# A change to a kernel

A Trainium2 kernel in Tile. Each change is traced through the code before it is run; then its result is given, and at the end why.

## The inputs

From the reference program:

~~~python
D_MODEL = 2048
BATCH = 1
SEQ = 256
DEPTH = 2
HEAD_DIM = 64
N_Q_HEADS = 16
N_KV_HEADS = 4
GQA_GROUP = N_Q_HEADS // N_KV_HEADS
ATTN_WIDTH = N_Q_HEADS * HEAD_DIM
KV_WIDTH = N_KV_HEADS * HEAD_DIM
WINDOW = 128
BLOCK = 128
SSM_WIDTH = D_MODEL // 2
SSM_GROUP_CH = 16
SSM_GROUPS = SSM_WIDTH // SSM_GROUP_CH
SSM_STATE = 64
DT_MIN = 1e-3
DT_MAX = 1e-1
D_FF = -(-8 * D_MODEL // (3 * 256)) * 256
OFF_Q = 0
OFF_K = OFF_Q + ATTN_WIDTH
OFF_V = OFF_K + KV_WIDTH
OFF_U = OFF_V + KV_WIDTH
OFF_G = OFF_U + SSM_WIDTH
IN_WIDTH = OFF_G + 2 * D_MODEL
RMS_EPS = 1e-6
kernel_name = "hybrid_swa_sink_s5_gated_block"
~~~

The reference program's inputs, by name, type and shape:

~~~text
x: float32 [1, 256, 2048]
norm_mix_g: float32 [2, 2048]
w_in: float32 [2, 2048, 6656]
gate_bias: float32 [2, 4096]
q_norm_g: float32 [2, 64]
k_norm_g: float32 [2, 64]
attn_sinks: float32 [2, 16]
ssm_lambda_re: float32 [2, 64, 64]
ssm_lambda_im: float32 [2, 64, 64]
ssm_log_dt: float32 [2, 64]
ssm_b_re: float32 [2, 64, 64, 16]
ssm_b_im: float32 [2, 64, 64, 16]
ssm_c_re: float32 [2, 64, 16, 64]
ssm_c_im: float32 [2, 64, 16, 64]
ssm_d: float32 [2, 1024]
ssm_glu_w: float32 [2, 1024, 1024]
ssm_glu_b: float32 [2, 1024]
w_attn_branch: float32 [2, 1024, 2048]
w_ssm_branch: float32 [2, 1024, 2048]
w_out: float32 [2, 2048, 2048]
norm_ffn_g: float32 [2, 2048]
w_ffn_in: float32 [2, 2048, 11264]
w_ffn_out: float32 [2, 5632, 2048]
~~~

## The kernel

This version passes the check below.

~~~python
import math
from contextlib import ExitStack
import numpy as np
import concourse.bass as bass
import concourse.tile as tile
from concourse import mybir
from concourse.masks import make_identity
F32 = mybir.dt.float32
F32R = mybir.dt.float32r
I32 = mybir.dt.int32
AF = mybir.ActivationFunctionType
ALU = mybir.AluOpType
AX = mybir.AxisListType
PSUM = bass.MemoryType.PSUM
P = 128
T = 256
D = 2048
L = 2
KT = D // P
DFF = 5632
FT = DFF // P
EPS = 1e-6
MASKED = -1e30
MAGIC = 12582912.0
CSLICE = 8
PARAMS = (
    ("norm_mix_g", 32),
    ("lam_re", 64),
    ("lam_im", 64),
    ("log_dt", 64),
    ("norm_ffn_g", 32),
    ("gate_bias", 64),
    ("glu_b", 16),
    ("d_skip", 16),
    ("qk_g", 4),
    ("sinks", 32),
)
FPARTS = (16, 16, 12)
DK = 4
SK = 4
class Weights:
    LOADS, PARTS = 4, 4
    def __init__(self, nc, pool):
        self.nc = nc
        self.pool = pool
        self.pieces = []
        self.raw = {}
        self.ready = {}
        self.n_loaded = 0
        self.n_split = 0
    def add(self, src, k0, k1):
        first = len(self.pieces)
        self.pieces += [src[:, k : min(k + SK, k1), :] for k in range(k0, k1, SK)]
        return range(first, len(self.pieces))
    def load(self, upto):
        while self.n_loaded <= min(upto, len(self.pieces) - 1):
            i = self.n_loaded
            src = self.pieces[i]
            w = self.pool.tile([P, SK, 256], F32, name=f"w32_{i}", tag="w32", bufs=self.LOADS)
            self.nc.sync.dma_start(w[:, : src.shape[1], :], src)
            self.raw[i] = (w, src.shape[1])
            self.n_loaded += 1
    def split(self, upto):
        nc = self.nc
        while self.n_split <= min(upto, len(self.pieces) - 1):
            i = self.n_split
            self.load(i)
            w, m = self.raw.pop(i)
            hi = self.pool.tile([P, SK, 256], F32R, name=f"whi_{i}", tag="whi", bufs=self.PARTS)
            lo = self.pool.tile([P, SK, 256], F32R, name=f"wlo_{i}", tag="wlo", bufs=self.PARTS)
            nc.scalar.copy(hi[:, :m, :], w[:, :m, :])
            nc.vector.tensor_sub(lo[:, :m, :], w[:, :m, :], hi[:, :m, :].bitcast(F32))
            self.ready[i] = (hi, lo, m)
            self.n_split += 1
    def get(self, i):
        self.split(i + self.PARTS - 2)
        self.load(i + self.PARTS - 2 + self.LOADS)
        return self.ready.pop(i)
class Clock:
    def __init__(self):
        self.now = 0
        self.jobs = {}
    def later(self, n, fn, *args):
        self.jobs.setdefault(self.now + max(n, 1), []).append((fn, args))
    def stages(self, n, gen, step=1):
        def go():
            if next(gen, "end") != "end":
                self.later(step, go)
        self.later(n, go)
    def tick(self):
        self.now += 1
        for fn, args in self.jobs.pop(self.now, []):
            fn(*args)
    def flush(self):
        while self.jobs:
            self.tick()
def build(ctx, tc, a, out):
    nc = tc.nc
    v, s, g, pe = nc.vector, nc.scalar, nc.gpsimd, nc.tensor
    ctx.enter_context(tc.manual_schedule())
    cst = ctx.enter_context(tc.tile_pool(name="cst", bufs=1))
    wp = ctx.enter_context(tc.tile_pool(name="wp", bufs=2))
    big = ctx.enter_context(tc.tile_pool(name="big", bufs=1))
    tmp = ctx.enter_context(tc.tile_pool(name="tmp", bufs=1))
    accp = ctx.enter_context(tc.tile_pool(name="accp", bufs=2, space=PSUM))
    auxp = ctx.enter_context(tc.tile_pool(name="auxp", bufs=4, space=PSUM))
    drp = ctx.enter_context(tc.tile_pool(name="drp", bufs=1, space=bass.MemoryType.DRAM))
    uid = [0]
    def nm(x):
        uid[0] += 1
        return f"{x}_{uid[0]}"
    def p8(x, shape, dt=F32):
        return big.tile(shape, dt, name=nm(x), tag="p8", bufs=8)
    def p32(x, shape, dt=F32):
        return big.tile(shape, dt, name=nm(x), tag="p32", bufs=2)
    def t2(x, shape=None, dt=F32):
        return tmp.tile(shape or [P, 2, T], dt, name=nm(x), tag="t2", bufs=7)
    def aux(x, shape=None):
        return auxp.tile(shape or [P, 512], F32, name=nm(x), tag="aux", bufs=4)
    ck = Clock()
    later, stages = ck.later, ck.stages
    W = Weights(nc, wp)
    plan = {}
    w_in, w_glu, w_ab, w_sb, w_o, w_fi, w_fo = (a[n] for n in ("w_in", "w_glu", "w_ab", "w_sb", "w_out", "w_fi", "w_fo"))
    def want(key, src, k0=0, k1=None):
        plan[key] = W.add(src, k0, src.shape[1] if k1 is None else k1)
    for l in range(L):
        for i in (6, 7, 8, 9, 4, 5, 0, 1, 2, 3, *range(10, 18)):
            want((l, "in", i), w_in[l, i])
        for i in range(8):
            want((l, "ab", i), w_ab[l, i])
        for i in range(18, 26):
            want((l, "in", i), w_in[l, i])
        for i in range(4):
            want((l, "glu", i), w_glu[l, i])
        for i in range(8):
            want((l, "sb", i), w_sb[l, i])
        for i in range(8):
            want((l, "o", i), w_o[l, i])
        f0 = 0
        for part, nf in enumerate(FPARTS):
            for i in range(f0 // 2, (f0 + nf) // 2):
                want((l, "fg", i), w_fi[l, i])
                want((l, "fu", i), w_fi[l, 22 + i])
            for i in range(8):
                want((l, "fo", part, i), w_fo[l, i], f0, f0 + nf)
            f0 += nf
    x_dram = a["x"].rearrange("(k p) t -> p k t", p=P)
    xs = [p8("x", [P, 8, T]) for _ in range(2)]
    for i in range(8):
        nc.sync.dma_start(xs[i // 4][:, 2 * (i % 4) : 2 * (i % 4) + 2, :], x_dram[:, 2 * i : 2 * i + 2, :])
        if i % 2 == 0:
            W.load(i // 2)
    ones = cst.tile([P, P], F32, name="ones")
    g.memset(ones, 1.0 / D)
    eps = cst.tile([P, 1], F32, name="eps")
    g.memset(eps, EPS)
    NC = L * 32
    params = cst.tile([P, sum(n for _, n in PARAMS)], F32, name="params")
    s.dma_start(params, a["params"])
    par, c0 = {}, 0
    for name, n in PARAMS:
        par[name] = params[:, c0 : c0 + n]
        c0 += n
    lam_r, lam_i, ldt, sinks = (par[n] for n in ("lam_re", "lam_im", "log_dt", "sinks"))
    g_mix, g_ffn, gate_b, glu_b, d_skip, qkg = (
        par[n].rearrange("p (l k) -> p l k", l=L) for n in ("norm_mix_g", "norm_ffn_g", "gate_bias", "glu_b", "d_skip", "qk_g")
    )
    ident = cst.tile([P, P], F32, name="ident")
    make_identity(nc, ident)
    blk = cst.tile([P, P], F32, name="blk")
    g.memset(blk, 0.0)
    g.memset(blk[0:64, 0:64], 1.0 / 64)
    g.memset(blk[64:128, 64:128], 1.0 / 64)
    ndist = cst.tile([P, 3, P], F32, name="ndist")
    for k, base in ((0, 0), (1, -P), (2, 0)):
        nd = ndist[:, k, :]
        g.iota(nd, pattern=[[1, P]], base=base, channel_multiplier=-1, allow_small_or_imprecise_dtypes=True)
        if base == 0:
            g.affine_select(out=nd, in_=nd, compare_op=ALU.is_ge, fill=MASKED, base=0, pattern=[[-1, P]], channel_multiplier=1)
        else:
            g.affine_select(out=nd, in_=nd, compare_op=ALU.is_gt, fill=MASKED, base=0, pattern=[[1, P]], channel_multiplier=-1)
    def slab(key, rhs, wide):
        ps = accp.tile([P, 2, 512], F32, name=nm("acc"), tag="acc", bufs=2)
        pieces = plan[key]
        k = 0
        for i in pieces:
            hi, lo, m = W.get(i)
            for j in range(m):
                x = rhs(k)
                end = i == pieces[-1] and j == m - 1
                for t in range(2):
                    wh, wl = (w[:, j, t * P : t * P + P] for w in (hi, lo))
                    if wide:
                        mm = [(ps[:, t, :], wh, x.rearrange("p a t -> p (a t)")), (ps[:, t, T:], wl, x[:, 0, :])]
                        if k > 0:
                            mm.reverse()
                    else:
                        mm = [(ps[:, t, :T], wh, x[:, 0, :]), (ps[:, t, :T], wh, x[:, 1, :]), (ps[:, t, :T], wl, x[:, 0, :])]
                    for n, (o, w, r) in enumerate(mm):
                        pe.matmul(o, w, r, start=k == 0 and n == 0, stop=end and n == len(mm) - 1, skip_group_check=True)
                k += 1
            ck.tick()
        return ps
    def joined(ps, x="j"):
        t = t2(x)
        v.tensor_reduce(t, ps.rearrange("p s (a t) -> p s t a", a=2), axis=AX.X, op=ALU.add)
        return t
    def over(r):
        return r.unsqueeze(1).to_broadcast([P, 2, T])
    def split(hi, lo, src):
        s.copy(hi, src)
        v.tensor_sub(lo, src, hi.bitcast(F32))
    table = [None]
    def tables(name):
        if table[0] != name:
            s.preload_act_table_set(name)
            table[0] = name
    def sigmoid(o, i, **kw):
        tables("sigmoid_and_others")
        s.activation(o, i, AF.Sigmoid, **kw)
    def rsqrt(y, ps, shape):
        tables("natural_log_exp_and_others")
        y0 = t2("rs0", shape)
        s.activation(y0, ps, AF.Ln, bias=eps[:, 0:1])
        s.activation(y0, y0, AF.Exp, scale=-0.5)
        e = t2("rs1", shape)
        v.scalar_tensor_tensor(e, ps, EPS, y0, ALU.add, ALU.mult)
        v.scalar_tensor_tensor(e, e, -0.5, y0, ALU.mult, ALU.mult)
        v.scalar_tensor_tensor(y, e, 1.5, y0, ALU.add, ALU.mult)
    class Norm:
        def __init__(self, gain, first=False):
            self.gain = gain
            self.first = first
            self.h = p32("h", [P, KT, 2, T], F32R)
            self.acc = tmp.tile([P, 2, T], F32, name=nm("ssq"), tag="ssq", bufs=1)
            self.r = tmp.tile([P, T], F32, name=nm("rms"), tag="rms", bufs=2)
        def feed(self, i, x):
            for r in range(2):
                k = 2 * i + r
                gk = self.gain[:, k : k + 1]
                hi, lo = self.h[:, k, 0, :], self.h[:, k, 1, :]
                s.activation(hi, x[:, r, :], AF.Copy, scale=gk)
                v.scalar_tensor_tensor(lo, x[:, r, :], gk, hi.bitcast(F32), ALU.mult, ALU.subtract)
            q = self.acc if i == 0 else t2("sq")
            e = g if self.first else v
            s.activation(q, x, AF.Square)
            if i > 0:
                e.tensor_add(self.acc, self.acc, q)
        def finish(self):
            ps = aux("ms")[:, :T]
            for r in range(2):
                pe.matmul(ps, ones, self.acc[:, r, :], start=r == 0, stop=r == 1)
            rsqrt(self.r, ps, [P, T])
        def rhs(self, k):
            return self.h[:, k, :, :]
    norm = Norm(g_mix[:, 0], first=True)
    W.split(0)
    for i in range(8):
        norm.feed(i, xs[i // 4][:, 2 * (i % 4) : 2 * (i % 4) + 2, :])
        if i % 4 == 1:
            W.split(i // 4 + 1)
    pmask = cst.tile([P, 2], F32, name="pmask")
    def vexp(dst, x, w):
        n, r, q = w
        v.tensor_scalar(dst, x, -103.9, 88.7, ALU.max, ALU.min)
        yield
        v.tensor_scalar(n, dst, math.log2(math.e), MAGIC, ALU.mult, ALU.add)
        yield
        v.tensor_scalar_sub(n, n, MAGIC)
        yield
        v.scalar_tensor_tensor(r, n, -0.693359375, dst, ALU.mult, ALU.add)
        yield
        v.scalar_tensor_tensor(r, n, 2.12194440e-4, r, ALU.mult, ALU.add)
        yield
        v.tensor_scalar_mul(q, r, 1.9875691500e-4)
        yield
        for c in (1.3981999507e-3, 8.3334519073e-3, 4.1665795894e-2, 1.6666665459e-1, 5.0000001201e-1):
            v.scalar_tensor_tensor(q, q, c, r, ALU.add, ALU.mult)
            yield
        v.scalar_tensor_tensor(q, q, 1.0, r, ALU.add, ALU.mult)
        yield
        v.tensor_scalar_add(dst, q, 1.0)
        yield
        half = r
        v.tensor_scalar(half, n, 0.5, MAGIC, ALU.mult, ALU.add)
        yield
        v.tensor_scalar_sub(half, half, MAGIC)
        yield
        v.tensor_sub(n, n, half)
        yield
        for m in (half, n):
            v.tensor_scalar(m, m, 127.0, 8388608.0, ALU.add, ALU.mult)
            yield
            v.tensor_copy(q.bitcast(I32), m)
            yield
            v.tensor_mul(dst, dst, q)
            yield
    def vsincos(sn, cs, x, w):
        n, r, z, q, m = w
        v.tensor_scalar(n, x, 2.0 / math.pi, MAGIC, ALU.mult, ALU.add)
        yield
        v.tensor_scalar_sub(n, n, MAGIC)
        yield
        v.scalar_tensor_tensor(r, n, -1.5703125, x, ALU.mult, ALU.add)
        yield
        v.scalar_tensor_tensor(r, n, -4.837512969970703125e-4, r, ALU.mult, ALU.add)
        yield
        v.scalar_tensor_tensor(r, n, -7.54978995489188216e-8, r, ALU.mult, ALU.add)
        yield
        v.tensor_mul(z, r, r)
        yield
        v.tensor_scalar_mul(q, z, -1.9515295891e-4)
        yield
        v.scalar_tensor_tensor(q, q, 8.3321608736e-3, z, ALU.add, ALU.mult)
        yield
        v.scalar_tensor_tensor(q, q, -1.6666654611e-1, z, ALU.add, ALU.mult)
        yield
        v.tensor_mul(q, q, r)
        yield
        v.tensor_add(sn, q, r)
        yield
        v.tensor_scalar_mul(q, z, 2.443315711809948e-5)
        yield
        v.scalar_tensor_tensor(q, q, -1.388731625493765e-3, z, ALU.add, ALU.mult)
        yield
        v.scalar_tensor_tensor(q, q, 4.166664568298827e-2, z, ALU.add, ALU.mult)
        yield
        v.scalar_tensor_tensor(q, q, -0.5, z, ALU.add, ALU.mult)
        yield
        v.tensor_scalar_add(cs, q, 1.0)
        yield
        h, b = r, z
        v.tensor_scalar(h, n, 0.5, -0.25, ALU.mult, ALU.add)
        yield
        v.tensor_scalar_add(h, h, MAGIC)
        yield
        v.tensor_scalar_sub(h, h, MAGIC)
        yield
        v.scalar_tensor_tensor(m, h, -2.0, n, ALU.mult, ALU.add)
        yield
        v.tensor_scalar(b, h, 0.5, -0.25, ALU.mult, ALU.add)
        yield
        v.tensor_scalar_add(b, b, MAGIC)
        yield
        v.tensor_scalar_sub(b, b, MAGIC)
        yield
        v.scalar_tensor_tensor(b, b, -2.0, h, ALU.mult, ALU.add)
        yield
        v.tensor_scalar(b, b, -2.0, 1.0, ALU.mult, ALU.add)
        yield
        om = n
        v.tensor_scalar(om, m, -1.0, 1.0, ALU.mult, ALU.add)
        yield
        v.tensor_mul(h, sn, om)
        yield
        v.tensor_mul(q, cs, m)
        yield
        v.tensor_mul(sn, sn, m)
        yield
        v.tensor_mul(cs, cs, om)
        yield
        v.tensor_sub(cs, cs, sn)
        yield
        v.tensor_add(sn, h, q)
        yield
        v.tensor_mul(cs, cs, b)
        yield
        v.tensor_mul(sn, sn, b)
        yield
    qg = cst.tile([P, L], F32, name="qg")
    a_r, a_i, f_r, f_i, n_ai = (cst.tile([P, NC], F32, name=x) for x in ("a_r", "a_i", "f_r", "f_i", "n_ai"))
    scan_c = cst.tile([P, L, 2, 2, 32], F32, name="scan_c")
    def coefficients():
        v.tensor_reduce(pmask, ident.rearrange("p (q g h) -> p g q h", g=2, h=16), axis=AX.XY, op=ALU.add)
        v.tensor_scalar_mul(qg, qkg[:, :, 0], 0.125)
        ww = p8("cw", [P, 11, NC])
        w = [ww[:, i, :] for i in range(8)]
        dt, mag, th = (ww[:, i, :] for i in range(8, 11))
        yield from vexp(dt, ldt, w[:3])
        v.tensor_mul(mag, lam_r, dt)
        v.tensor_mul(th, lam_i, dt)
        chains = [vexp(mag, mag, w[:3]), vsincos(a_i, a_r, th, w[3:8])]
        while chains:
            chains = [c for c in chains if next(c, "end") != "end"]
            yield
        den, p, q, ar1, p2, q2 = w[:6]
        v.tensor_mul(a_r, a_r, mag)
        v.tensor_mul(a_i, a_i, mag)
        v.tensor_mul(den, lam_r, lam_r)
        v.tensor_scalar_sub(ar1, a_r, 1.0)
        v.tensor_mul(p2, lam_i, lam_i)
        yield
        v.tensor_mul(p, ar1, lam_r)
        v.tensor_mul(q, a_i, lam_i)
        v.tensor_add(den, den, p2)
        v.tensor_mul(p2, a_i, lam_r)
        v.tensor_mul(q2, ar1, lam_i)
        yield
        v.tensor_add(f_r, p, q)
        v.reciprocal(p, den)
        v.tensor_sub(f_i, p2, q2)
        yield
        v.tensor_mul(f_r, f_r, p)
        v.tensor_mul(f_i, f_i, p)
        v.tensor_mul(p, a_r, a_r)
        v.tensor_mul(q, a_i, a_i)
        v.tensor_mul(q2, a_r, a_i)
        yield
        v.tensor_sub(p, p, q)
        v.tensor_scalar_mul(n_ai, a_i, -1.0)
        v.tensor_scalar_mul(q2, q2, 2.0)
        for l in range(L):
            f = slice(32 * l, 32 * l + 32)
            yield
            v.tensor_copy(scan_c[:, l, 0, 0, :], p[:, f])
            v.tensor_copy(scan_c[:, l, 1, 1, :], p[:, f])
            v.tensor_copy(scan_c[:, l, 1, 0, :], q2[:, f])
            v.tensor_scalar_mul(scan_c[:, l, 0, 1, :], q2[:, f], -1.0)
    def sliced(gen, n):
        for i, _ in enumerate(gen):
            if i % n == n - 1:
                yield
    def per_pair(c, l):
        return c[:, 32 * l : 32 * l + 32].unsqueeze(2).to_broadcast([P, 32, 16])
    HALF = (slice(0, 64), slice(64, 128))
    def cplx(e, dst_r, dst_i, c, x, w):
        e.tensor_mul(w[0], c[0], x[0])
        e.tensor_mul(w[1], c[1], x[1])
        for h in range(2):
            e.tensor_sub(dst_r(h), w[0][HALF[h]], w[1][HALF[h]])
        e.tensor_mul(w[0], c[0], x[1])
        e.tensor_mul(w[1], c[1], x[0])
        for h in range(2):
            e.tensor_add(dst_i(h), w[0][HALF[h]], w[1][HALF[h]])
    ssm = {}
    def prepare(l, e, pause):
        bw = p32("pw", [P, 8192])
        en = [bw[:, 2048 * i : 2048 * i + 2048].rearrange("p (q r m c) -> p q r m c", q=16, r=2, m=2) for i in range(2)]
        sm = [bw[:, 4096 + 512 * i : 4608 + 512 * i].rearrange("p (q c) -> p q c", q=32) for i in range(8)]
        b_c, w, bb, cc = sm[0:2], sm[2:4], sm[4:6], sm[6:8]
        for t, n in zip(b_c + cc, ("b_re", "b_im", "c_re", "c_im")):
            g.dma_start(t, a[n][:, l])
        for x in en:
            g.memset(x, 0.0)
        yield
        def place(x, m, h):
            return x[HALF[h], :, :, m, 16 * h : 16 * h + 16].rearrange("p q r c -> p (q r) c")
        f, ab = ((per_pair(f_r, l), per_pair(f_i, l)), (per_pair(a_r, l), per_pair(a_i, l)))
        cplx(e, lambda h: bb[0][HALF[h]], lambda h: bb[1][HALF[h]], f, b_c, w)
        yield
        for ri in range(2):
            for h in range(2):
                s.copy(place(en[ri], 1, h), bb[ri][HALF[h]])
        cplx(e, lambda h: place(en[0], 0, h), lambda h: place(en[1], 0, h), ab, bb, w)
        e.tensor_scalar_mul(cc[1], cc[1], -1.0)
        for _ in range(pause):
            yield
        bt = [p8("bt", [P, 16, P]) for _ in range(2)]
        for ri in range(2):
            for q in range(4):
                ps = aux("bt")
                for i in range(4):
                    pe.transpose(ps[:, P * i : P * i + P], en[ri][:, 4 * q + i].rearrange("p r m c -> p (r m c)"), ident)
                s.copy(bt[ri][:, 4 * q : 4 * q + 4, :].rearrange("p q c -> p (q c)"), ps)
                if q % 2:
                    yield
        k0 = cst.tile([P, 8, P], F32, name=nm("k0"), tag="k0")
        g.memset(k0, 0.0)
        ps = aux("k0")
        for pr in range(32):
            o = 32 * (pr % 4)
            for ri in range(2):
                pe.matmul(
                    ps[o : o + 32, 16 * (pr // 4) : 16 * (pr // 4) + 16],
                    en[ri][:, pr // 2, pr % 2, 1, :],
                    cc[ri][:, pr, :],
                    start=ri == 0,
                    stop=ri == 1,
                    skip_group_check=True,
                )
        yield
        for j in range(4):
            f = slice(32 * j, 32 * j + 32)
            v.tensor_mul(
                k0[f, :, f].rearrange("p k (g c) -> p k g c", g=2),
                ps[f, :P].rearrange("p (k c) -> p k c", k=8).unsqueeze(2).to_broadcast([32, 8, 2, 16]),
                pmask[f].unsqueeze(1).unsqueeze(3).to_broadcast([32, 8, 2, 16]),
            )
        ssm[l] = (bt, k0)
    x_scr = drp.tile([D, T], F32, name="x_scr")
    x_scr_v = x_scr.rearrange("(k p) t -> p k t", p=P)
    out_v = out.rearrange("(k p) t -> p k t", p=P)
    def layer(l, norm):
        last_layer = l == L - 1
        rms = norm.r
        t0 = ck.now
        def at(n, fn, *args):
            later(t0 + n - ck.now, fn, *args)
        u = p8("u", [P, 8, 2, P])
        ur = p8("ur", [P, 16, P])
        def evict_u(i, ps):
            v.tensor_mul(
                u[:, 2 * i : 2 * i + 2, :, :].rearrange("p s m c -> p s c m"),
                ps[:, :, :T].rearrange("p s (c m) -> p s c m", m=2),
                over(rms).rearrange("p s (c m) -> p s c m", m=2),
            )
            for j in range(4):
                for m in range(2):
                    o = 64 * (j % 2) + 32 * m
                    dst, src = ur[o : o + 32, 4 * i + j // 2 : 4 * i + 4 : 2, :], u[32 * j : 32 * j + 32, 2 * i : 2 * i + 2, m, :]
                    if m:
                        v.tensor_copy(dst, src)
                    else:
                        s.copy(dst, src)
        hold = {}
        def states_in(n):
            if n == 0:
                hold["S"] = p32("S", [P, P, 2, 32])
            S, bt = hold["S"], ssm[l][0]
            q4, r = n // 2, n % 2
            ps = aux("v")
            o = 64 * r
            for i in range(2):
                for ri in range(2):
                    c0 = P * (2 * i + ri)
                    pe.matmul(ps[:, c0 : c0 + P], bt[ri][o : o + 64, 2 * q4 + i, :], ur[o : o + 64, 2 * q4 + i, :], start=True, stop=True)
            s.copy(
                S[:, :, :, 4 * q4 + r : 4 * q4 + r + 3 : 2].rearrange("p c r q -> p q r c"),
                ps.rearrange("p (q r c) -> p q r c", q=2, r=2),
            )
        at(2 if l else 6, norm.finish)
        for i in range(4):
            ps = slab((l, "in", 6 + i), norm.rhs, False)
            later(1 if i else 3, evict_u, i, ps)
        v0 = 20 if l else 27
        for n in range(16):
            at(v0 + n // 2, states_in, n)
        def scan(first, last):
            S = hold["S"]
            for c in range(first, last):
                pr = tmp.tile([P, 2, 2, 32], F32, name=nm("sc"), tag="sc", bufs=2)
                v.tensor_mul(pr, scan_c[:, l], S[:, c - 1].unsqueeze(1).to_broadcast([P, 2, 2, 32]))
                v.tensor_add(S[:, c], S[:, c], pr[:, :, 0, :])
                v.tensor_add(S[:, c], S[:, c], pr[:, :, 1, :])
        s0, s1 = v0 + 10, 108
        for n in range(s0, s1):
            c = [1 + (P - 1) * (m - s0) // (s1 - s0) for m in (n, n + 1)]
            at(n, scan, *c)
        q = p8("q", [P, 8, T])
        kv = p8("kv", [P, 8, T])
        kt, vt, vs = kv[:, 0:2, :], kv[:, 2:4, :], kv[:, 4:6, :]
        def normed(z, ps, gain):
            v.tensor_mul(z, ps[:, :, :T], over(rms))
            sq = t2("qsq")
            s.activation(sq, z, AF.Square)
            yield
            yield
            pq = aux("qn")
            pe.matmul(pq, blk, sq.rearrange("p a t -> p (a t)"), start=True, stop=True)
            rs = t2("qrs")
            rsqrt(rs, pq.rearrange("p (a t) -> p a t", a=2), [P, 2, T])
            v.scalar_tensor_tensor(z, z, gain, rs, ALU.mult, ALU.mult)
        def values(ps):
            v.tensor_mul(vt, ps[:, :, :T], over(rms))
            yield
            yield
            pt = aux("vt")
            for n in range(2):
                for j in range(2):
                    pe.transpose(pt[:, 256 * n + P * j : 256 * n + P * j + P], vt[:, j, P * n : P * n + P], ident)
            s.copy(vs, pt.rearrange("p (n c) -> p n c", n=2))
        ps = slab((l, "in", 4), norm.rhs, False)
        stages(1, normed(kt, ps, qkg[:, l, 1:2]))
        ps = slab((l, "in", 5), norm.rhs, False)
        stages(1, values(ps))
        for i in range(4):
            ps = slab((l, "in", i), norm.rhs, False)
            stages(1, normed(q[:, 2 * i : 2 * i + 2, :], ps, qg[:, l : l + 1]))
        ya = [p8("ya", [P, 4, 2, T], F32R) for _ in range(2)]
        def attend(j):
            aa, ii = j // 4, j % 4
            scs, pss = [], []
            sm = tmp.tile([P, 8, 2, 2], F32, name=nm("sm"), tag="sm", bufs=2)
            mx, nmx, es, den, rd = (sm[:, i] for i in range(5))
            sk = sinks[:, 16 * l + 2 * j : 16 * l + 2 * j + 2]
            for b in range(2):
                o = 64 * b
                ps = aux("sc")
                pss.append(ps)
                pe.matmul(ps[:, 0:P], q[o : o + 64, j, 0:P], kt[o : o + 64, aa, 0:P], start=True, stop=True)
                pe.matmul(ps[:, P : 3 * P], q[o : o + 64, j, P : 2 * P], kt[o : o + 64, aa, :], start=True, stop=True)
                sc = t2("scs", [P, 3, P])
                scs.append(sc)
                head = 8 * aa + 4 * b + ii
                s.activation(sc, ndist, AF.Copy, scale=2.0 ** (-8.0 * (head + 1) / 16))
            for b in range(2):
                pv = pss[b][:, : 3 * P].rearrange("p (k s) -> p k s", k=3)
                for n in range(2):
                    f = slice(n, 2 * n + 1)
                    v.tensor_tensor_reduce(scs[b][:, f, :], scs[b][:, f, :], pv[:, f, :], 1.0, sk[:, b : b + 1], ALU.add, ALU.max, accum_out=mx[:, b, n : n + 1])
            v.tensor_scalar_mul(nmx, mx, -1.0)
            v.tensor_add(es, sk.unsqueeze(2).to_broadcast([P, 2, 2]), nmx)
            yield
            for b in range(2):
                for n in range(2):
                    z = scs[b][:, n : 2 * n + 1, :]
                    s.activation(z, z, AF.Exp, bias=nmx[:, b, n : n + 1], accum_out=den[:, b, n : n + 1])
            s.activation(es, es, AF.Exp)
            v.tensor_add(den, den, es)
            v.reciprocal(rd, den)
            for b in range(2):
                for n in range(2):
                    z = scs[b][:, n : 2 * n + 1, :]
                    v.tensor_scalar_mul(z, z, rd[:, b, n : n + 1])
            yield
            yield
            pts = []
            for b in range(2):
                pt = aux("pt")
                for k in range(3):
                    pe.transpose(pt[:, P * k : P * k + P], scs[b][:, k, :], ident)
                x = t2("pts", [P, 3, P])
                s.copy(x.rearrange("p k c -> p (k c)"), pt[:, : 3 * P])
                pts.append(x)
            yield
            yp = aux("y")
            for b in range(2):
                o = 64 * b
                vv = slice(P * aa + o, P * aa + o + 64)
                pe.matmul(yp[o : o + 64, 0:P], vs[:, 0, vv], pts[b][:, 0, :], start=True, stop=True)
                for k in range(2):
                    pe.matmul(yp[o : o + 64, P : 2 * P], vs[:, k, vv], pts[b][:, 1 + k, :], start=k == 0, stop=k == 1)
            split(ya[j // 4][:, j % 4, 0, :], ya[j // 4][:, j % 4, 1, :], yp[:, :T])
        for j in range(8):
            stages(1 + 4 * j - (j == 7), attend(j))
        ga = []
        def evict_ga(i, ps):
            v.tensor_mul(ga[i // 4][:, 2 * (i % 4) : 2 * (i % 4) + 2, :], ps[:, :, :T], over(rms))
        for i in range(8):
            if i % 4 == 0:
                ga.append(p8("ga", [P, 8, T]))
            ps = slab((l, "in", 10 + i), norm.rhs, False)
            later(1, evict_ga, i, ps)
        def sigmoids():
            for i in range(16):
                t = ga[i // 8][:, i % 8, :]
                sigmoid(t, t, bias=gate_b[:, l, i : i + 1])
                if i % 4 == 3:
                    yield
        stages(2, sigmoids())
        def evict_ab(i, ps):
            t = ga[i // 4][:, 2 * (i % 4) : 2 * (i % 4) + 2, :]
            v.tensor_mul(t, t, ps[:, :, :T])
        for i in range(8):
            ps = slab((l, "ab", i), lambda k: ya[k // 4][:, k % 4, :, :], False)
            later(1, evict_ab, i, ps)
        def c_matrices():
            cw = p8("cc", [P, 4, 32, 16])
            cc = [cw[:, i] for i in range(4)]
            for t, n in zip(cc, ("c_re", "c_im")):
                g.dma_start(t, a[n][:, l])
            cb, ca = (p8("cb", [P, 2, 32, 32]) for _ in range(2))
            hold["c"] = (cb, ca)
            g.memset(cb, 0.0)
            g.memset(ca, 0.0)
            yield
            def place(x, ri, h):
                return x[HALF[h], ri, :, 16 * h : 16 * h + 16]
            v.tensor_scalar_mul(cc[1], cc[1], -1.0)
            for ri in range(2):
                for h in range(2):
                    s.copy(place(cb, ri, h), cc[ri][HALF[h]])
            yield
            cplx(v, lambda h: place(ca, 0, h), lambda h: place(ca, 1, h), (per_pair(a_r, l), per_pair(n_ai, l)), cc[0:2], cc[2:4])
        stages(3, c_matrices())
        gs = []
        def evict_gs(i, ps):
            t = t2("gs")
            v.tensor_mul(t, ps[:, :, :T], over(rms))
            for r in range(2):
                sigmoid(gs[i // 4][:, 2 * (i % 4) + r, :], t[:, r, :], bias=gate_b[:, l, 16 + 2 * i + r : 17 + 2 * i + r])
        def channels(k):
            if k == 0:
                hold["y"] = p8("y", [P, 8, T])
                hold["yg"] = None
            y, S, (cb, ca), k0 = hold["y"], hold["S"], hold["c"], ssm[l][1]
            ps = aux("ys")
            pe.matmul(ps[:, 0:P], k0[:, k, :], u[:, k, 0, :], start=True, stop=False, skip_group_check=True)
            for ri in range(2):
                for i in range(4):
                    o, pr = 32 * i, 4 * k + i
                    pe.matmul(ps[o : o + 32, 1:P], ca[:, ri, pr, :], S[:, 0 : P - 1, ri, pr], start=False, stop=ri == 1, skip_group_check=True)
            for i in range(4):
                o, pr = 32 * i, 4 * k + i
                for ri in range(2):
                    pe.matmul(ps[o : o + 32, P : 2 * P], cb[:, ri, pr, :], S[:, :, ri, pr], start=ri == 0, stop=ri == 1, skip_group_check=True)
            v.scalar_tensor_tensor(
                y[:, k, :].rearrange("p (c m) -> p m c", m=2),
                u[:, k, :, :],
                d_skip[:, l, k : k + 1],
                ps[:, :T].rearrange("p (m c) -> p m c", m=2),
                ALU.mult,
                ALU.add,
            )
        def gelu(k):
            if k == 0:
                hold["yg"] = p32("yg", [P, 2, 8, 2, T], F32R)
            yg = hold["yg"]
            yy = hold["y"][:, 2 * k : 2 * k + 2, :]
            e = t2("gl")
            s.activation(e, yy, AF.Square)
            v.tensor_scalar(e, e, 0.044715, 1.0, ALU.mult, ALU.add)
            v.tensor_mul(e, e, yy)
            s.activation(e, e, AF.Tanh, scale=math.sqrt(2.0 / math.pi))
            yield
            v.tensor_scalar(e, e, 1.0, 0.5, ALU.add, ALU.mult)
            v.tensor_mul(yy, yy, e)
            split(yg[:, 0, 2 * k : 2 * k + 2, 0, :], yg[:, 0, 2 * k : 2 * k + 2, 1, :], yy)
        for k in range(8):
            at(s1 + k // 2, channels, k)
        for k in range(4):
            stages(t0 + s1 + 5 + k - ck.now, gelu(k))
        for i in range(8):
            if i % 4 == 0:
                gs.append(p8("gs", [P, 8, T]))
            ps = slab((l, "in", 18 + i), norm.rhs, False)
            later(1, evict_gs, i, ps)
        yg, y = hold["yg"], hold["y"]
        def evict_glu(i, ps):
            t = t2("glu")
            for r in range(2):
                sigmoid(t[:, r, :], ps[:, r, :T], bias=glu_b[:, l, 2 * i + r : 2 * i + r + 1])
            v.tensor_mul(t, t, y[:, 2 * i : 2 * i + 2, :])
            split(yg[:, 1, 2 * i : 2 * i + 2, 0, :], yg[:, 1, 2 * i : 2 * i + 2, 1, :], t)
        for i in range(4):
            ps = slab((l, "glu", i), lambda k: yg[:, 0, k, :, :], False)
            evict_glu(i, ps)
        mg = p32("mg", [P, KT, 2, T], F32R)
        def evict_sb(i, ps):
            t = t2("sb")
            f = slice(2 * (i % 4), 2 * (i % 4) + 2)
            v.tensor_mul(t, ps[:, :, :T], gs[i // 4][:, f, :])
            v.tensor_add(t, t, ga[i // 4][:, f, :])
            split(mg[:, 2 * i : 2 * i + 2, 0, :], mg[:, 2 * i : 2 * i + 2, 1, :], t)
        for i in range(8):
            ps = slab((l, "sb", i), lambda k: yg[:, 1, k, :, :], False)
            if i < 7:
                later(1, evict_sb, i, ps)
            else:
                evict_sb(i, ps)
        norm2 = Norm(g_ffn[:, l])
        xn = [p8("xn", [P, 8, T]) for _ in range(2)]
        src = x_dram if l == 0 else x_scr_v
        def x_tile(i):
            return xn[i // 4][:, 2 * (i % 4) : 2 * (i % 4) + 2, :]
        for i in range(8):
            xo = t2("xo")
            g.dma_start(xo, src[:, 2 * i : 2 * i + 2, :])
            ps = slab((l, "o", i), lambda k: mg[:, k, :, :], True)
            t = x_tile(i)
            v.tensor_add(t, xo, ps[:, :, :T])
            v.tensor_add(t, t, ps[:, :, T:])
            norm2.feed(i, t)
        later(2, norm2.finish)
        nxt = None
        if not last_layer:
            stages(30, prepare(l + 1, v, 2), 3)
        def gate(ps, i):
            t = joined(ps)
            v.tensor_mul(t, t, over(norm2.r))
            sg = t2("sg")
            sigmoid(sg, t)
            hold["g", i] = (t, sg)
            yield
            v.tensor_mul(t, t, sg)
            v.tensor_mul(t, t, over(norm2.r))
        def up(ps, i, hh):
            t, sg = hold.pop(("g", i))
            x = joined(ps)
            v.tensor_mul(x, x, t)
            split(hh[:, :, 0, :], hh[:, :, 1, :], x)
        f0 = 0
        for part, nf in enumerate(FPARTS):
            hid = [p8("hid", [P, 4, 2, T], F32R) for _ in range(nf // 4)]
            for i in range(nf // 2):
                ps = slab((l, "fg", f0 // 2 + i), norm2.rhs, True)
                stages(3 if part == 0 and i == 0 else 1, gate(ps, i))
                ps = slab((l, "fu", f0 // 2 + i), norm2.rhs, True)
                hh = hid[i // 2][:, 2 * (i % 2) : 2 * (i % 2) + 2]
                if i < nf // 2 - 1:
                    later(1, up, ps, i, hh)
                else:
                    up(ps, i, hh)
            last = part == len(FPARTS) - 1
            for i in range(8):
                ps = slab((l, "fo", part, i), lambda k: hid[k // 4][:, k % 4, :, :], True)
                t = x_tile(i)
                v.tensor_add(t, t, ps[:, :, :T])
                v.tensor_add(t, t, ps[:, :, T:])
                if last:
                    if last_layer:
                        nc.sync.dma_start(out_v[:, 2 * i : 2 * i + 2, :], t)
                    else:
                        g.dma_start(x_scr_v[:, 2 * i : 2 * i + 2, :], t)
                        if nxt is None:
                            nxt = Norm(g_mix[:, l + 1])
                        nxt.feed(i, t)
            f0 += nf
        return nxt
    stages(1, sliced(coefficients(), CSLICE))
    first = prepare(0, g, 7)
    later(1, next, first)
    stages(12, first)
    for l in range(L):
        norm = layer(l, norm)
    ck.flush()
def _layout(inputs):
    A = {k: np.asarray(w) for k, w in inputs.items()}
    def slabs(w):
        l, k, n = w.shape
        return w.reshape(l, k // P, P, n // 256, 256).transpose(0, 3, 2, 1, 4)
    def features(w):
        l, n = w.shape
        return w.reshape(l, n // P, P).transpose(2, 0, 1)
    w_in = A["w_in"]
    wq = w_in[:, :, :1024].reshape(L, D, 2, 2, 4, 64).transpose(0, 1, 2, 4, 3, 5).reshape(L, D, 1024)
    w_ab = A["w_attn_branch"].reshape(L, 2, 2, 4, 64, D).transpose(0, 1, 3, 2, 4, 5).reshape(L, 1024, D)
    p = {
        "norm_mix_g": features(A["norm_mix_g"]),
        "norm_ffn_g": features(A["norm_ffn_g"]),
        "lam_re": A["ssm_lambda_re"].reshape(L, 32, 2, 64).transpose(2, 3, 0, 1),
        "lam_im": A["ssm_lambda_im"].reshape(L, 32, 2, 64).transpose(2, 3, 0, 1),
        "log_dt": A["ssm_log_dt"].reshape(L, 32, 2).transpose(2, 0, 1)[:, None].repeat(64, axis=1),
        "gate_bias": features(A["gate_bias"]),
        "glu_b": features(A["ssm_glu_b"]),
        "d_skip": features(A["ssm_d"]),
        "qk_g": np.tile(np.stack([A["q_norm_g"].T, A["k_norm_g"].T], axis=2), (2, 1, 1)),
        "sinks": A["attn_sinks"].reshape(1, L, 2, 2, 4).transpose(0, 1, 2, 4, 3).repeat(P, axis=0),
    }
    r = {
        "x": A["x"][0].T,
        "params": np.concatenate([p[n].reshape(P, -1) for n, _ in PARAMS], axis=1),
        "b_re": A["ssm_b_re"].reshape(L, 32, 2, 64, 16).transpose(2, 3, 0, 1, 4).reshape(P, L, 32, 16),
        "b_im": A["ssm_b_im"].reshape(L, 32, 2, 64, 16).transpose(2, 3, 0, 1, 4).reshape(P, L, 32, 16),
        "c_re": A["ssm_c_re"].reshape(L, 32, 2, 16, 64).transpose(2, 4, 0, 1, 3).reshape(P, L, 32, 16),
        "c_im": A["ssm_c_im"].reshape(L, 32, 2, 16, 64).transpose(2, 4, 0, 1, 3).reshape(P, L, 32, 16),
        "w_in": slabs(np.concatenate([wq, w_in[:, :, 1024:]], axis=2)),
        "w_glu": slabs(A["ssm_glu_w"]),
        "w_ab": slabs(w_ab),
        "w_sb": slabs(A["w_ssm_branch"]),
        "w_out": slabs(A["w_out"]),
        "w_fi": slabs(A["w_ffn_in"]),
        "w_fo": slabs(A["w_ffn_out"]),
    }
    return {k: np.ascontiguousarray(w) for k, w in r.items()}
def kernel(**inputs):
    import concourse.bacc as bacc
    from concourse.bass_utils import run_bass_kernel_spmd
    arrays = _layout(inputs)
    nc = bacc.Bacc("TRN2", target_bir_lowering=False, num_devices=1)
    aps = {k: nc.dram_tensor(f"in_{k}", w.shape, F32, kind="ExternalInput").ap() for k, w in arrays.items()}
    out = nc.dram_tensor("out_x", (D, T), F32, kind="ExternalOutput").ap()
    with tile.TileContext(nc) as tc, ExitStack() as ctx:
        build(ctx, tc, aps, out)
    got = run_bass_kernel_spmd(nc, [{f"in_{k}": w for k, w in arrays.items()}], core_ids=[0])
    x = got.results[0]["out_x"]
    return np.ascontiguousarray(x.T)[None]
~~~

## The check

Each version is built for the chip and then run in the instruction-level simulator with its race detector on. The run must end, and the outputs must be finite and agree with the reference within bounds. A version can fail by a data race, a semaphore race, a deadlock, NaN or inf, wrong values, a read of memory that it has not written, or a refusal by the build. The simulator fills memory that was never written with NaN and refuses most reads of bytes that still belong to an earlier tile. Tile gives a tile its slot at its first write; tiles of one tag take their slots in the order in which the code first writes them, while other ready work may be reordered; a deadlock over slots is found when the kernel is built. The race detector takes semaphore waits and drains, with what follows from them, as order. Queue order serves between TensorE's matmuls and transposes, except in the row-tile case below; on another engine it does not order a compute instruction's write after an earlier compute instruction's read, whatever the distance. It also counts as data races, when nothing orders them, two engines on one PSUM bank and 32-partition quadrant, reads included; two matmuls from different row tiles of one tiling mode into one bank and quadrant; and two Pool instructions in which different Q7 cores both read or both write the same 16 partitions, the cores being counted from each operand's start partition. A wait on an engine's compute instruction covers its earlier compute instructions. Most reads of SBUF or PSUM bytes last written under another tensor's name are refused, padding included.

## Change 1, to the kernel above

~~~diff
--- before.py
+++ after.py
@@ -47,7 +47,8 @@
         self.raw = {}
         self.ready = {}
         self.n_loaded = 0
-        self.n_split = 0
+        self.n_high = 0
+        self.n_low = 0
     def add(self, src, k0, k1):
         first = len(self.pieces)
         self.pieces += [src[:, k : min(k + SK, k1), :] for k in range(k0, k1, SK)]
@@ -60,21 +61,28 @@
             self.nc.sync.dma_start(w[:, : src.shape[1], :], src)
             self.raw[i] = (w, src.shape[1])
             self.n_loaded += 1
-    def split(self, upto):
-        nc = self.nc
-        while self.n_split <= min(upto, len(self.pieces) - 1):
-            i = self.n_split
+    def high(self, upto):
+        while self.n_high <= min(upto, len(self.pieces) - 1):
+            i = self.n_high
             self.load(i)
-            w, m = self.raw.pop(i)
+            w, m = self.raw[i]
             hi = self.pool.tile([P, SK, 256], F32R, name=f"whi_{i}", tag="whi", bufs=self.PARTS)
+            self.nc.scalar.copy(hi[:, :m, :], w[:, :m, :])
+            self.raw[i] = (w, m, hi)
+            self.n_high += 1
+    def low(self, upto):
+        self.high(upto)
+        while self.n_low <= min(upto, len(self.pieces) - 1):
+            i = self.n_low
+            w, m, hi = self.raw.pop(i)
             lo = self.pool.tile([P, SK, 256], F32R, name=f"wlo_{i}", tag="wlo", bufs=self.PARTS)
-            nc.scalar.copy(hi[:, :m, :], w[:, :m, :])
-            nc.vector.tensor_sub(lo[:, :m, :], w[:, :m, :], hi[:, :m, :].bitcast(F32))
+            self.nc.vector.tensor_sub(lo[:, :m, :], w[:, :m, :], hi[:, :m, :].bitcast(F32))
             self.ready[i] = (hi, lo, m)
-            self.n_split += 1
+            self.n_low += 1
     def get(self, i):
-        self.split(i + self.PARTS - 2)
-        self.load(i + self.PARTS - 2 + self.LOADS)
+        self.high(i + 3)
+        self.low(i + 2)
+        self.load(i + 2 + self.LOADS)
         return self.ready.pop(i)
 class Clock:
     def __init__(self):
@@ -86,7 +94,10 @@
         def go():
             if next(gen, "end") != "end":
                 self.later(step, go)
-        self.later(n, go)
+        if n > 0:
+            self.later(n, go)
+        else:
+            go()
     def tick(self):
         self.now += 1
         for fn, args in self.jobs.pop(self.now, []):
@@ -210,7 +221,7 @@
         return r.unsqueeze(1).to_broadcast([P, 2, T])
     def split(hi, lo, src):
         s.copy(hi, src)
-        v.tensor_sub(lo, src, hi.bitcast(F32))
+        later(1, v.tensor_sub, lo, src, hi.bitcast(F32))
     table = [None]
     def tables(name):
         if table[0] != name:
@@ -224,6 +235,7 @@
         y0 = t2("rs0", shape)
         s.activation(y0, ps, AF.Ln, bias=eps[:, 0:1])
         s.activation(y0, y0, AF.Exp, scale=-0.5)
+        yield
         e = t2("rs1", shape)
         v.scalar_tensor_tensor(e, ps, EPS, y0, ALU.add, ALU.mult)
         v.scalar_tensor_tensor(e, e, -0.5, y0, ALU.mult, ALU.mult)
@@ -236,30 +248,34 @@
             self.acc = tmp.tile([P, 2, T], F32, name=nm("ssq"), tag="ssq", bufs=1)
             self.r = tmp.tile([P, T], F32, name=nm("rms"), tag="rms", bufs=2)
         def feed(self, i, x):
-            for r in range(2):
-                k = 2 * i + r
-                gk = self.gain[:, k : k + 1]
-                hi, lo = self.h[:, k, 0, :], self.h[:, k, 1, :]
-                s.activation(hi, x[:, r, :], AF.Copy, scale=gk)
-                v.scalar_tensor_tensor(lo, x[:, r, :], gk, hi.bitcast(F32), ALU.mult, ALU.subtract)
+            ks = (2 * i, 2 * i + 1)
+            for r, k in enumerate(ks):
+                s.activation(self.h[:, k, 0, :], x[:, r, :], AF.Copy, scale=self.gain[:, k : k + 1])
             q = self.acc if i == 0 else t2("sq")
-            e = g if self.first else v
             s.activation(q, x, AF.Square)
-            if i > 0:
-                e.tensor_add(self.acc, self.acc, q)
+            def rest():
+                for r, k in enumerate(ks):
+                    hi, lo = self.h[:, k, 0, :], self.h[:, k, 1, :]
+                    v.scalar_tensor_tensor(lo, x[:, r, :], self.gain[:, k : k + 1], hi.bitcast(F32), ALU.mult, ALU.subtract)
+                if i > 0:
+                    (g if self.first else v).tensor_add(self.acc, self.acc, q)
+            if self.first:
+                rest()
+            else:
+                later(1, rest)
         def finish(self):
             ps = aux("ms")[:, :T]
             for r in range(2):
                 pe.matmul(ps, ones, self.acc[:, r, :], start=r == 0, stop=r == 1)
-            rsqrt(self.r, ps, [P, T])
+            yield from rsqrt(self.r, ps, [P, T])
         def rhs(self, k):
             return self.h[:, k, :, :]
     norm = Norm(g_mix[:, 0], first=True)
-    W.split(0)
+    W.low(0)
     for i in range(8):
         norm.feed(i, xs[i // 4][:, 2 * (i % 4) : 2 * (i % 4) + 2, :])
         if i % 4 == 1:
-            W.split(i // 4 + 1)
+            W.low(i // 4 + 1)
     pmask = cst.tile([P, 2], F32, name="pmask")
     def vexp(dst, x, w):
         n, r, q = w
@@ -427,10 +443,13 @@
     def cplx(e, dst_r, dst_i, c, x, w):
         e.tensor_mul(w[0], c[0], x[0])
         e.tensor_mul(w[1], c[1], x[1])
+        yield
         for h in range(2):
             e.tensor_sub(dst_r(h), w[0][HALF[h]], w[1][HALF[h]])
+        yield
         e.tensor_mul(w[0], c[0], x[1])
         e.tensor_mul(w[1], c[1], x[0])
+        yield
         for h in range(2):
             e.tensor_add(dst_i(h), w[0][HALF[h]], w[1][HALF[h]])
     ssm = {}
@@ -447,12 +466,13 @@
         def place(x, m, h):
             return x[HALF[h], :, :, m, 16 * h : 16 * h + 16].rearrange("p q r c -> p (q r) c")
         f, ab = ((per_pair(f_r, l), per_pair(f_i, l)), (per_pair(a_r, l), per_pair(a_i, l)))
-        cplx(e, lambda h: bb[0][HALF[h]], lambda h: bb[1][HALF[h]], f, b_c, w)
+        yield from cplx(e, lambda h: bb[0][HALF[h]], lambda h: bb[1][HALF[h]], f, b_c, w)
         yield
         for ri in range(2):
             for h in range(2):
                 s.copy(place(en[ri], 1, h), bb[ri][HALF[h]])
-        cplx(e, lambda h: place(en[0], 0, h), lambda h: place(en[1], 0, h), ab, bb, w)
+        yield
+        yield from cplx(e, lambda h: place(en[0], 0, h), lambda h: place(en[1], 0, h), ab, bb, w)
         e.tensor_scalar_mul(cc[1], cc[1], -1.0)
         for _ in range(pause):
             yield
@@ -529,21 +549,24 @@
                 S[:, :, :, 4 * q4 + r : 4 * q4 + r + 3 : 2].rearrange("p c r q -> p q r c"),
                 ps.rearrange("p (q r c) -> p q r c", q=2, r=2),
             )
-        at(2 if l else 6, norm.finish)
+        at(2 if l else 6, stages, 0, norm.finish())
         for i in range(4):
             ps = slab((l, "in", 6 + i), norm.rhs, False)
             later(1 if i else 3, evict_u, i, ps)
-        v0 = 20 if l else 27
+        v0 = 20 if l else 29
         for n in range(16):
             at(v0 + n // 2, states_in, n)
         def scan(first, last):
             S = hold["S"]
             for c in range(first, last):
-                pr = tmp.tile([P, 2, 2, 32], F32, name=nm("sc"), tag="sc", bufs=2)
-                v.tensor_mul(pr, scan_c[:, l], S[:, c - 1].unsqueeze(1).to_broadcast([P, 2, 2, 32]))
-                v.tensor_add(S[:, c], S[:, c], pr[:, :, 0, :])
-                v.tensor_add(S[:, c], S[:, c], pr[:, :, 1, :])
-        s0, s1 = v0 + 10, 108
+                prs = [tmp.tile([P, 2, 2, 16], F32, name=nm("sc"), tag="sc", bufs=4) for _ in range(2)]
+                fs = (slice(0, 16), slice(16, 32))
+                for pr, f in zip(prs, fs):
+                    v.tensor_mul(pr, scan_c[:, l, :, :, f], S[:, c - 1, :, f].unsqueeze(1).to_broadcast([P, 2, 2, 16]))
+                for r in range(2):
+                    for pr, f in zip(prs, fs):
+                        v.tensor_add(S[:, c, :, f], S[:, c, :, f], pr[:, :, r, :])
+        s0, s1 = v0 + 9, 109
         for n in range(s0, s1):
             c = [1 + (P - 1) * (m - s0) // (s1 - s0) for m in (n, n + 1)]
             at(n, scan, *c)
@@ -552,14 +575,14 @@
         kt, vt, vs = kv[:, 0:2, :], kv[:, 2:4, :], kv[:, 4:6, :]
         def normed(z, ps, gain):
             v.tensor_mul(z, ps[:, :, :T], over(rms))
+            yield
             sq = t2("qsq")
             s.activation(sq, z, AF.Square)
-            yield
             yield
             pq = aux("qn")
             pe.matmul(pq, blk, sq.rearrange("p a t -> p (a t)"), start=True, stop=True)
             rs = t2("qrs")
-            rsqrt(rs, pq.rearrange("p (a t) -> p a t", a=2), [P, 2, T])
+            yield from rsqrt(rs, pq.rearrange("p (a t) -> p a t", a=2), [P, 2, T])
             v.scalar_tensor_tensor(z, z, gain, rs, ALU.mult, ALU.mult)
         def values(ps):
             v.tensor_mul(vt, ps[:, :, :T], over(rms))
@@ -672,7 +695,7 @@
                 for h in range(2):
                     s.copy(place(cb, ri, h), cc[ri][HALF[h]])
             yield
-            cplx(v, lambda h: place(ca, 0, h), lambda h: place(ca, 1, h), (per_pair(a_r, l), per_pair(n_ai, l)), cc[0:2], cc[2:4])
+            yield from cplx(v, lambda h: place(ca, 0, h), lambda h: place(ca, 1, h), (per_pair(a_r, l), per_pair(n_ai, l)), cc[0:2], cc[2:4])
         stages(3, c_matrices())
         gs = []
         def evict_gs(i, ps):
@@ -710,8 +733,10 @@
             yy = hold["y"][:, 2 * k : 2 * k + 2, :]
             e = t2("gl")
             s.activation(e, yy, AF.Square)
+            yield
             v.tensor_scalar(e, e, 0.044715, 1.0, ALU.mult, ALU.add)
             v.tensor_mul(e, e, yy)
+            tables("sigmoid_and_others")
             s.activation(e, e, AF.Tanh, scale=math.sqrt(2.0 / math.pi))
             yield
             v.tensor_scalar(e, e, 1.0, 0.5, ALU.add, ALU.mult)
@@ -720,7 +745,7 @@
         for k in range(8):
             at(s1 + k // 2, channels, k)
         for k in range(4):
-            stages(t0 + s1 + 5 + k - ck.now, gelu(k))
+            stages(t0 + s1 + 2 + k - ck.now, gelu(k))
         for i in range(8):
             if i % 4 == 0:
                 gs.append(p8("gs", [P, 8, T]))
@@ -731,11 +756,13 @@
             t = t2("glu")
             for r in range(2):
                 sigmoid(t[:, r, :], ps[:, r, :T], bias=glu_b[:, l, 2 * i + r : 2 * i + r + 1])
+            if i < 3:
+                yield
             v.tensor_mul(t, t, y[:, 2 * i : 2 * i + 2, :])
             split(yg[:, 1, 2 * i : 2 * i + 2, 0, :], yg[:, 1, 2 * i : 2 * i + 2, 1, :], t)
         for i in range(4):
             ps = slab((l, "glu", i), lambda k: yg[:, 0, k, :, :], False)
-            evict_glu(i, ps)
+            stages(0, evict_glu(i, ps))
         mg = p32("mg", [P, KT, 2, T], F32R)
         def evict_sb(i, ps):
             t = t2("sb")
@@ -762,10 +789,10 @@
             v.tensor_add(t, xo, ps[:, :, :T])
             v.tensor_add(t, t, ps[:, :, T:])
             norm2.feed(i, t)
-        later(2, norm2.finish)
+        stages(2, norm2.finish())
         nxt = None
         if not last_layer:
-            stages(30, prepare(l + 1, v, 2), 3)
+            stages(30, prepare(l + 1, v, 2), 2)
         def gate(ps, i):
             t = joined(ps)
             v.tensor_mul(t, t, over(norm2.r))
@@ -809,7 +836,7 @@
             f0 += nf
         return nxt
     stages(1, sliced(coefficients(), CSLICE))
-    first = prepare(0, g, 7)
+    first = prepare(0, g, 2)
     later(1, next, first)
     stages(12, first)
     for l in range(L):
~~~

### Trace

1. Hunks in order.
- `Weights.split` becomes `high` and `low`, over tags w32, whi and wlo (4 buffers each).
- `stages` with n = 0 now runs its first step at once.
- `split` puts its `tensor_sub` one tick later.
- `rsqrt` and `finish` become generators with one yield. `feed` defers `rest` unless `first`.
- `cplx` gains three yields, and `prepare` gains one plus a shorter pause.
- `norm.finish` is started by `at(2 if l else 6, stages, 0, ...)`. v0 is 29 for layer 0.
- The scan runs in halves, tag "sc" 4 buffers of [P,2,2,16], with s0 = v0+9 and s1 = 109.
- `normed` has a moved yield, and `gelu` and `evict_glu` gain one each. `prepare` of the next layer steps by 2.

2. Weights. `get(0)` calls `high(3)`, so hi 0..3 fill four slots. `get(i)` writes hi i+3 into the slot of i-1, whose matmuls were emitted in the previous trip. `low(i+2)` holds lo i..i+2. `load(i+6)` takes the w32 slot of i+2, whose last reader is the `low(i+2)` just emitted. Piece i+3 has been read by `high` and stays in `raw` until the next `get`. `self.raw[i]` is a pair when `high` unpacks it and a triple when `low` pops it. At the tail both loops are capped by `len(self.pieces) - 1`. No slot cycle arises here.

3. Clock arithmetic for layer 0, where t0 = 0. A `w_in` slab has 16 k-tiles, so 4 pieces and 4 ticks. `at(6, stages, 0, norm.finish())` puts an entry in jobs[6]. Slab (0,"in",6) ends with now = 4. Then `later(1 if i else 3, evict_u, i, ps)` with i = 0 puts `evict_u` in jobs[4+3] = jobs[7].

4. Tick 6 falls inside slab (0,"in",7). It calls `stages(0, gen)`, hence `go()` directly. `next(gen)` emits the two `ones` matmuls, then Ln and Exp into y0, and stops at the new `yield` in `rsqrt`. At that point `self.r` has no write. `go` then calls `self.later(step, go)` with step 1, which appends to jobs[7].

5. Does jobs[7] put the resumption before `evict_u`? `later` uses `setdefault(...).append`, and `tick` runs the list from front to back. `evict_u` was appended at now = 4, the resumption at now = 6. The list therefore holds `evict_u` first. It emits `v.tensor_mul(u..., ps[...], over(rms)...)`, with rms = `norm.r`, before `v.scalar_tensor_tensor(y, e, 1.5, y0, ...)` has been emitted for that tile. No other line writes `self.r`.

6. Was this closed before the change? `finish` wrote r wholly within tick 6, one tick ahead of `evict_u`. The yield consumed exactly that tick, and neither the 6 nor the 3 was altered. Tile derives dependencies from the order of emission, so the read precedes the sole write and the later write becomes a write after a read. `rms` is fresh, so its bytes were never written under that name.

7. Layer 1 is different: `finish` starts at t0+2 and r is written at t0+3, with `evict_u(0)` at t0+7. For norm2, `stages(2, norm2.finish())` writes r at +3. The first gate runs at 4 + 3 = +7. Both are in order.

8. Deferred lo parts. Attention j = 7 starts 28 ticks after its registration and has four yields, so its final part is at 32 and lo at 33. The eight ga slabs take 32 ticks. Slab ab 0 reads k 0..3, ticks to 33, and only then reads k = 7. That closes by one tick. The last `evict_glu` writes lo at +1 and k = 6,7 are read in the second piece. For mg, k = 14,15 are read in the fourth piece. For hid with nf = 12, the last tiles are read in the third piece. All three come after the tick.

9. `feed` with deferred `rest`. For `nxt.feed(7)`, `rest` runs at t0+1 and finish at t0+2, and lo of k = 14,15 is read after t0+3. The sum into `acc` therefore precedes the `ones` matmul.

10. First `prepare`, resumed at 12: `cplx` spans 12..15, copies are at 16, the second `cplx` at 17..20, transposes at 22..25, the k0 matmuls at 26 and the masking at 27. `states_in` begins at 29, so bt and k0 exist and the p32 slot of `pw` is free for S.

11. Scan and channels. The last `scan` is at tick 108 with c reaching 127, and `channels(0)` is at 109. In the scan each half reads `S[:, c-1, :, f]` and adds both r parts of its own product. scan_c sliced by f matches the shape [P,2,2,16], so the values are unchanged. `gelu(0)` at 111 reads channels 0,1 from 109. `gelu(3)` at 114 reads channels 6,7 from 112. yg is first written at 113, after the last read of S at 112. The glu slabs start at 40+32+16+32 = 120, beyond the last gelu lo at 117.

12. Weighing. The slots of tag t2 were not summed over every overlap, so a deadlock there remains possible. The order in jobs[7] is certain, and lies at the first eviction of layer 0. The forecast is that `evict_u(0)` reads the rms tile before any write, met as a read of unwritten memory. It could surface at the build as a slot problem, since a slot comes only with the first write, but the fault itself is the unwritten read.

Verdict before the run: it reads memory that it has not written, or goes out of bounds (chance of passing: 4 in 100).

### Result

The version read memory that it had not written, or went out of bounds.

~~~text
RuntimeError: Attempt to read data for sbuf tensor rms_5_125 (id: 20) accessed memory that's uninitialized
~~~

## Trying a fix

Steps 4 and 5 found this fault. The message's `rms_5_125` is the tile behind `norm.r`, which `evict_u(0)` reads from `jobs[7]` ahead of its only write. The repair must supply the tick that the new yield took; starting `finish` at tick 5 does so and leaves the evictions alone.

~~~diff
--- before.py
+++ after.py
@@ -550,5 +550,5 @@
                 ps.rearrange("p (q r c) -> p q r c", q=2, r=2),
             )
-        at(2 if l else 6, stages, 0, norm.finish())
+        at(2 if l else 5, stages, 0, norm.finish())
         for i in range(4):
             ps = slab((l, "in", 6 + i), norm.rhs, False)
~~~

Ln and Exp are emitted at tick 5 and the tile is written at tick 6, before `evict_u(0)` at tick 7. All feeds of this norm precede layer 0, so the sum is complete. The ones matmuls keep one aux slot for two ticks, before the transposes at 22. The t2, p8 and p32 tags stay within 7, 8 and 2 when the later overlaps are counted. A slot or race fault hidden so far is the remaining risk. Chance of passing: 87 in 100.

The patched version passed the check.

The run confirms that the rms tile is now written before `evict_u(0)` reads it, and that no slot, race or value fault was hidden behind the first; the patched version was not run on a chip. The patch cures the fault and gives up no part of the change. It starts the ones matmuls, Ln and Exp one tick earlier in layer 0. Moving the first eviction to tick 8 is another place to mend, untested.

## Why change 1 failed

The rule comes from the code: `tick` runs its list in append order, and dependencies follow emission order, so a read emitted before the only write of its tile has no producer. Before the change `finish` wrote r entirely within tick 6, which protected the eviction. A chip would be harmed too (not run): the first slab of u would be scaled by whatever the buffer held, because the write is emitted after the read.

The trace in hindsight. Steps 3 to 5 decided it, and they hold. Step 12 left the t2 slots unsummed and held a slot deadlock possible. The result settles that doubt: the program was built and reached the simulator's read check, and the patched version passed. The trace named no second fault.

To carry over. When a producer in a tick-based emission scheme is split by a yield, recompute the tick of its final write and compare it with the first reader's tick. The write must come first. If the ticks are equal, compare the order in which the two were appended to the list.
